# A change to a kernel

A Trainium2 kernel in Tile for eight cores. Each change is traced through the code before it is run; then its result is given, and at the end why.

## The inputs

From the reference program:

~~~python
D_MODEL = 2048
BATCH = 1
SEQ = 256
DEPTH = 1
CHUNK = 64
NORM_EPS = 1e-6
GDN_HEADS = 8
GDN_HEAD_DIM = 128
GDN_WIDTH = GDN_HEADS * GDN_HEAD_DIM
GDN_CONV = 4
ATT_HEADS = 8
ATT_HEAD_DIM = 128
ATT_WIDTH = ATT_HEADS * ATT_HEAD_DIM
ATT_LEFT_CHUNKS = 8
BAND = (ATT_LEFT_CHUNKS + 1) * CHUNK
REL_MAX = 256
REL_SIZE = REL_MAX + CHUNK
D_FF = 5504
IN_SPLIT = (GDN_WIDTH, GDN_WIDTH, GDN_WIDTH, GDN_WIDTH, GDN_HEADS, GDN_HEADS,
            ATT_WIDTH, ATT_WIDTH, ATT_WIDTH, D_MODEL, D_MODEL)
IN_WIDTH = sum(IN_SPLIT)
kernel_name = "hybrid_gdn_chunkattn_macaron_block"
_drawn_inputs = setup_float32
def setup_float32(seed: int = 0) -> dict:
    key = jax.random.key(0)
    ks = jax.random.split(key, 24)
    f32 = jnp.float32
    L = DEPTH
    nrm = lambda k, shape, fan_in: jax.random.normal(k, shape, f32) * (fan_in ** -0.5)
    gain = lambda k, shape: 1.0 + 0.02 * jax.random.normal(k, shape, f32)
    dt = jnp.exp(jax.random.uniform(ks[8], (L, GDN_HEADS), f32, math.log(1e-3), math.log(1e-1)))
    return {
        "x": jax.random.normal(ks[0], (BATCH, SEQ, D_MODEL), f32),
        "ffn1_norm": gain(ks[1], (L, D_MODEL)),
        "ffn1_w_gate": nrm(ks[2], (L, D_MODEL, D_FF), D_MODEL),
        "ffn1_w_up": nrm(ks[3], (L, D_MODEL, D_FF), D_MODEL),
        "ffn1_w_down": nrm(ks[4], (L, D_FF, D_MODEL), D_FF),
        "mix_norm": gain(ks[5], (L, D_MODEL)),
        "w_in": nrm(ks[6], (L, D_MODEL, IN_WIDTH), D_MODEL),
        "gdn_conv": nrm(ks[7], (L, GDN_CONV, 3 * GDN_WIDTH), GDN_CONV),
        "gdn_A_log": jnp.log(jax.random.uniform(ks[9], (L, GDN_HEADS), f32, 1.0, 16.0)),
        "gdn_dt_bias": dt + jnp.log(-jnp.expm1(-dt)),
        "gdn_out_norm": gain(ks[10], (L, GDN_HEAD_DIM)),
        "att_q_norm": gain(ks[11], (L, ATT_HEAD_DIM)),
        "att_k_norm": gain(ks[12], (L, ATT_HEAD_DIM)),
        "att_rel_bias": 0.1 * jax.random.normal(ks[13], (L, ATT_HEADS, REL_SIZE), f32),
        "w_branch_gdn": nrm(ks[14], (L, GDN_WIDTH, D_MODEL), GDN_WIDTH),
        "w_branch_att": nrm(ks[15], (L, ATT_WIDTH, D_MODEL), ATT_WIDTH),
        "w_out": nrm(ks[16], (L, D_MODEL, D_MODEL), D_MODEL),
        "ffn2_norm": gain(ks[17], (L, D_MODEL)),
        "ffn2_w_gate": nrm(ks[18], (L, D_MODEL, D_FF), D_MODEL),
        "ffn2_w_up": nrm(ks[19], (L, D_MODEL, D_FF), D_MODEL),
        "ffn2_w_down": nrm(ks[20], (L, D_FF, D_MODEL), D_FF),
    }
def setup_float32(seed=0):
    import zlib
    import numpy as np
    out = dict(_drawn_inputs(seed))
    spreads = {}
    factors = {'ffn1_norm': 5.903,
     'mix_norm': 5.132,
     'gdn_out_norm': 8.0,
     'att_q_norm': 8.0,
     'att_k_norm': 8.0,
     'att_rel_bias': 29.238,
     'ffn2_norm': 22.304}
    for name, (base, spread) in spreads.items():
        noise = np.random.default_rng([zlib.crc32(name.encode()), seed]).standard_normal(out[name].shape)
        drawn = base * np.exp(spread * noise) if base else spread * noise
        out[name] = __import__('jax').numpy.asarray(drawn.astype(out[name].dtype))
    for name, factor in factors.items():
        out[name] = (out[name] * factor).astype(out[name].dtype)
    return out
def setup_inputs():
    return {k: jnp.asarray(v).astype(jnp.bfloat16) for k, v in setup_float32(0).items()}
~~~

## The kernel

This version passes the check below. Parts that the changes do not touch are left out, as marked.

~~~python
import ml_dtypes
import numpy as np
import concourse.bass as bass
from concourse import mybir
F32 = mybir.dt.float32
BF = mybir.dt.bfloat16
H16 = mybir.dt.float16
ACT = mybir.ActivationFunctionType
OP = mybir.AluOpType
AX = mybir.AxisListType
ALL = ("core_a", "core_b", "hbm")
T = 256
EPS = 1e-6
NF = 5
TAIL = 48
def input_shard_spec():
    col = (None, None, ALL)
    return {
        "ffn1_w_gate": col, "ffn1_w_up": col, "ffn1_w_down": col,
        "ffn2_w_gate": col, "ffn2_w_up": col, "ffn2_w_down": col,
        "w_branch_gdn": col, "w_branch_att": col, "w_out": col,
        "mix_norm": (None, ALL), "ffn2_norm": (None, ALL),
        "gdn_A_log": (None, ALL), "gdn_dt_bias": (None, ALL),
        "att_rel_bias": (None, ALL, None),
    }
def _tables():
    sel = np.zeros((8, 128, 2), np.float32)
    for p in range(8):
        for r in range(8):
            sel[p, r * 16 + p, 0] = 1
            sel[p, r * 16 + 8 + p, 1] = 1
    return sel
def kernel(tc, ins, outs):
    nc = tc.nc
    PE, DVE, SC, GP, SP = nc.tensor, nc.vector, nc.scalar, nc.gpsimd, nc.sync
    G = [list(range(8))]
# ... lines 37 to 41 left out
    with contextlib.ExitStack() as es:
        sb = es.enter_context(tc.sbuf_pool(name="sb", bufs=1))
        ps = es.enter_context(tc.psum_pool(name="ps", bufs=1))
        def S(shape, dt, name, tag=None, bufs=None):
            kw = {}
            if tag:
                kw["tag"] = tag
            if bufs:
                kw["bufs"] = bufs
            return sb.tile(shape, dt, name=name, **kw)
        cnt = [0]
        def acc():
            cnt[0] += 1
            return ps.tile([128, 2, T], F32, name=f"acc{cnt[0]}", tag="acc", bufs=4)
        def misc(shape=(128, 512), dt=F32):
            cnt[0] += 1
            return ps.tile(list(shape), dt, name=f"misc{cnt[0]}", tag="misc", bufs=3)
        def att(shape=(128, 512), dt=F32):
            cnt[0] += 1
            return ps.tile(list(shape), dt, name=f"att{cnt[0]}", tag="att", bufs=1)
        C = {"order": True}
        def pe(i):
            if C["order"]:
                dep(i, C.get("pe"), False)
                C["pe"] = i
            return i
        def mm(o, l, r, start, stop):
            return pe(PE.matmul(o, l, r, start=start, stop=stop))
        def mma(o, l, r, start, stop):
            return pe(PE.matmul(o, l, r, start=start, stop=stop, skip_group_check=True))
        def tr(o, i, ident):
            return pe(PE.transpose(o, i, ident))
        def dep(ins, on, sync=True):
            if on is not None:
                tc.add_manual_dep(ins.ins, on.ins.name, mybir.DependencyInfo(
                    mybir.DependencyClass.Sync if sync else mybir.DependencyClass.NoSync,
                    mybir.DependencyReason.DATA), reason="order")
        flight = []
        def load(dst, src, kb, on=None, window=2048, **kw):
            i = SP.dma_start(out=dst, in_=src, **kw)
            dep(i, on)
            tot = kb
            for j_, k_ in reversed(flight):
                if tot + k_ > window:
                    dep(i, j_)
                    break
                tot += k_
            flight.append((i, kb))
            return i
# ... lines 91 to 94 left out
        def load_x(q):
            SP.dma_start(out=xtt[:, :, q * 512:(q + 1) * 512],
                         in_=ins["x"][0, :, q * 512:(q + 1) * 512].rearrange("(t p) c -> p t c", p=128))
        load_x(0)
        SP.dma_start(out=n1r[:], in_=ins["ffn1_norm"][0, :].rearrange("(k p) -> k p", p=128))
        MC = [(0, 384), (384, 304)]
        def load_gu(pre, i, nm, on=None, split=4, window=2048):
            o, n = MC[i]
            w = S([128, 16, n], BF, f"{pre}{nm}{i}", tag=f"w{nm}{i}")
            k = 16 // split
            parts = []
            for q in range(split):
                parts.append(lambda on=on, q=q: load(w[:, q * k:(q + 1) * k, :], ins[f"{pre}_w_{nm}"][0, q * k * 128:(q + 1) * k * 128, o:o + n]
                                              .rearrange("(k p) c -> p k c", p=128), 4 * n // split, on, window))
            return w, parts
        def issue(parts):
            for f in parts:
                f()
        def load_d(pre, p, on=None, window=2048):
            v = ins[f"{pre}_w_down"][0].rearrange("(r f) c -> f r c", r=8)
            if p < NF:
                w = S([128, 8, 256], BF, f"{pre}dn{p}", tag=f"wdn{p}")
                load(w[:], v[p * 128:p * 128 + 128], 512, on, window)
                return w
            w = S([128, 3, 256], BF, f"{pre}dn{p}", tag=f"wdn{p}")
            vt = ins[f"{pre}_w_down"][0].rearrange("(r f) c -> r f c", r=8)
            for b in range(3):
                load(w[:, b, :], vt[:, 640 + b * 16:656 + b * 16, :], 64, on, window)
            return w
        K = {}
        def consts():
# ... lines 126 to 135 left out
            SP.dma_start(out=wab[:], in_=ins["w_in"][0][bass.ds(pid * 256, 256), 4096:4112].rearrange("(k p) c -> p k c", p=128))
            K.update(xo=xo, cwr=cwr, wab=wab)
        def consts_late():
            sel = S([128, 2], BF, "sel")
# ... lines 140 to 150 left out
            SP.dma_start(out=Hb[:], in_=bass.AP(rel, 64, [[1, 128], [1, 128]]))
            K.update(sel=sel, alog=alog, dtb=dtb, Ha=Ha, Hb=Hb)
        wg1, wu1 = [], []
        for i in range(2):
# ... lines 155 to 165 left out
        win = ins["w_in"][0]
        segs = {"gq": 0, "gk": 1024, "gv": 2048, "gz": 3072, "aq": 4112, "ak": 5136, "av": 6160}
        wi = {}
        xo = K["xo"]
        def load_seg(n, on=None, half=None):
            if n not in wi:
                if n == "av":
                    pr = S([128, 2, 16, 128], BF, "wi_vz", tag="wi_vz")
                    wi["av"], wi["gz"] = pr[:, 0], pr[:, 1]
                else:
                    wi[n] = S([128, 16, 128], BF, "wi_" + n, tag="wi_" + n)
            ks = slice(0, 16) if half is None else slice(half * 4, half * 4 + 4)
            load(wi[n][:, ks, :], win[ks.start * 128:ks.stop * 128, bass.ds(pid * 128 + segs[n], 128)]
                 .rearrange("(k p) c -> p k c", p=128), 1024 if half is None else 256, on)
        def load_gate(n, o, parts=1):
            w = S([128, 16, 256], BF, "wi_" + n)
            m = 16 // parts
            for q in range(parts):
                load(w[:, q * m:(q + 1) * m, :], win[q * m * 128:(q + 1) * m * 128, bass.ds(pid * 256 + o, 256)]
                     .rearrange("(k p) c -> p k c", p=128), 1024 // parts)
            wi[n] = w
        wbr = {}
        def load_br(n, on=None):
            if not wbr:
                C["wbr"] = S([128, 2, 8, 256], BF, "wbr", tag="wup1")
            w = C["wbr"][:, len(wbr)]
            load(w, ins["w_branch_" + n][0].rearrange("(h p) c -> p h c", p=128), 512, on)
            wbr[n] = w
        idb = S([128, 128], BF, "idb")
        GP.memset(idb[:], 1.0)
        GP.affine_select(out=idb[:], in_=idb[:], pattern=[[-1, 128]], compare_op=OP.is_equal, fill=0.0, base=0,
                         channel_multiplier=1)
        idf_t = S([128, 128], F32, "idf")
# ... lines 199 to 211 left out
        def split(hi, lo, src):
            DVE.tensor_copy(out=hi, in_=src)
            return DVE.tensor_tensor(out=lo, in0=src, in1=hi, op=OP.subtract)
        LN = lambda o, i, scale=1.0: sact(out=o, in_=i, func=ACT.Ln, bias=epsc[:], scale=scale)
        def rs(o, i, scale, tmp):
            LN(tmp, i, scale)
            return sact(out=o, in_=tmp, func=ACT.Exp, scale=-0.5)
        def sigmoid(v, src):
            sact(out=v, in_=src, func=ACT.Exp, scale=-1.0)
            sact(out=v, in_=v, func=ACT.Ln, bias=onesf[:, 0:1])
            sact(out=v, in_=v, func=ACT.Exp, scale=-1.0)
        tab = {"pre": None}
        def table(name, after=None):
            i = SC.preload_act_table_set(name)
            dep(i, after, False)
            tab["pre"] = i
        def sact(**kw):
            i = SC.activation(**kw)
            dep(i, tab["pre"], False)
            return i
        tn = ["L128", "L64", "U64", "L32", "U32", "Ld", "Ud", "caus", "J"]
        masks = S([128, len(tn), 128], BF, "masks")
        M = {n: masks[:, i, :] for i, n in enumerate(tn)}
        def make_masks():
            def asel(v, pattern, op, base, cm):
                GP.affine_select(out=v, in_=v, pattern=pattern, compare_op=op, fill=0.0, base=base, channel_multiplier=cm)
            GP.memset(masks[:, 0:5, :], 0.0)
            GP.memset(masks[:, 5:9, :], 1.0)
# ... lines 240 to 292 left out
        def x_sq(q):
            for t in range(2):
                i = sact(out=junk[:], in_=xtt[:, t, q * 512:(q + 1) * 512], func=ACT.Square, accum_out=ssq4[:, t, q:q + 1])
                dep(i, C.get("eva"), False)
                C["eva"] = i
        def x_stats():
            ssq0 = S([128, 2], F32, "ssq0")
            DVE.tensor_reduce(out=ssq0[:], in_=ssq4[:], axis=AX.X, op=OP.add)
            tm0 = S([128, 2], F32, "tm0")
            last_exp = rs(rs0[:], ssq0[:], 1.0 / 2048, tm0[:])
            split(rsh[:, 0], rsh[:, 1], rs0[:])
            table("silu_and_others", last_exp)
        def x_bcast():
            p = misc()
            for t in range(2):
                for s in range(2):
                    mma(p[:, t * 128:(t + 1) * 128], rsh[:, s, t:t + 1].to_broadcast([128, 128]), idb[:],
                        t == 0 and s == 0, s == 1)
            DVE.tensor_copy(out=rbc1[:], in_=p[:, 0:256])
        def ffn_up(pre, wg, wu, rhs_of, halves, rbc, cc, recvs, acts, after=None, mid=None):
            banks, started = {}, set()
            for gi_, ms in enumerate(((0, 1, 2), (3, 4, 5))):
# ... lines 315 to 376 left out
                for m in ms:
# ... lines 378 to 383 left out
                    DVE.tensor_tensor(out=g[:], in0=gp, in1=rbc[0:n], op=OP.mult)
                    C["silu"] = sact(out=g[:], in_=g[:], func=ACT.Silu)
                    DVE.tensor_tensor(out=u[:], in0=up, in1=rb, op=OP.mult)
                    C["evd"] = fin_ = DVE.tensor_tensor(out=a[:], in0=g[:], in1=u[:], op=OP.mult)
# ... lines 388 to 393 left out
        def act_tiles(pre):
            return [S([128, 8 if m < 5 else 3, T], BF, f"{pre}act{m}", tag=f"act{m}") for m in range(6)]
# ... lines 396 to 401 left out
        def coll(shared, n):
            with tc.collective(replica_groups=G, shared_outs=[s_[:] for s_ in shared], sems=n) as cc:
                C["cc"], C["s"] = cc, list(cc.sems)
                yield cc
        cs = es.enter_context(contextlib.ExitStack())
        def open_coll(shared, n):
            cs.close()
            return cs.enter_context(coll(shared, n))
        def send(dst, src, pat="R p f -> S p R f"):
            s = C["s"].pop()
            d = dst if isinstance(dst, bass.AP) else dst[:]
            inc = C["cc"].remote_dma_broadcast_einops(d, src if isinstance(src, bass.AP) else src[:], remote_sem=s, repeat=pat)
            C["cc"].wait_inc(s, inc, acquire=[d])
        wg2, wu2, wd2 = [None] * 2, [None] * 2, [None] * 6
        if True:
            cc = open_coll(acts1 + [x1t, st1, abg], 10)
            recvs = [C["s"].pop() for _ in range(6)]
            def after1(m, on):
                if m >= 3:
                    wd1[m] = load_d("ffn1", m, on, 2048)
                if m == 5:
                    load_seg("gk")
            x_part(0)
            ffn_up("f1", wg1, wu1, lambda kt, h: hT[:, kt, :], [None], rbc1, cc, recvs, acts1, after1)
            consts_late()
            load_seg("gq", None, 0)
            sel, alog, dtb, cwr, Ha, Hb, wab = [K[n] for n in ("sel", "alog", "dtb", "cwr", "Ha", "Hb", "wab")]
            table("natural_log_exp_and_others", C["silu"])
            pn = misc((128, 7), BF)
            tr(pn[:], nrow[:], idb[0:7, 0:7])
# ... lines 432 to 442 left out
            tr(pcw[:], cwr[:], idb[0:12, 0:12])
            DVE.tensor_copy(out=cwf[:].rearrange("p s k -> p (s k)"), in_=pcw[:])
            yb = [acc(), acc()]
            for p, j in ((0, 0), (0, 1), (1, 0), (1, 1), (2, 0), (2, 1), (3, 0), (3, 1), (4, 0), (5, 0), (4, 1), (5, 1)):
                for r in range(8 if p < 5 else 3):
                    mma(yb[j][:, 0, :], wd1[p][:, r, j * 128:(j + 1) * 128], acts1[p][:, r, :],
                        p == 0 and r == 0, p == 5 and r == 2)
            dgt = S([128, 2048], BF, "dgt", tag="wdn0")
            dg = dgt[:].rearrange("p (a b) -> p a b", b=128)
            for s in range(3):
                for k in range(4):
                    DVE.tensor_scalar(out=dg[:, s * 4 + k, :], in0=idb[:], scalar1=cwf[:, s, k:k + 1], scalar2=None, op0=OP.mult)
            def keep_warm(n):
                p = att()
                for _ in range(n):
                    mm(p[:, 0:256], onesb[:], masks[:, 0:2, :], start=True, stop=True)
            def residual_send(pre, yb, coef, base, normf, xall, st, with_ab=None, after=None):
                xT = base
                wc = S([128, 2], F32, pre + "wc")
                DVE.tensor_scalar(out=wc[:], in0=normf, scalar1=coef, scalar2=None, op0=OP.mult)
                xw = [S([128, T], F32, pre + f"xw{j}", tag="ffg", bufs=2) for j in range(2)]
                for j in range(2):
                    DVE.tensor_scalar(out=xw[j][:], in0=base[:, j, :], scalar1=normf[:, j:j + 1], scalar2=None,
                                      op0=OP.mult)
                pay = [S([128, T], BF, pre + f"pay{j}", tag=f"pay{j}") for j in range(2)]
                sq = S([128, 2, T], BF, pre + "sq", tag="sq")
                sp_ps = misc()
                if with_ab is not None:
                    ab_ps = misc()
                for j in range(2):
                    pi = DVE.scalar_tensor_tensor(out=pay[j][:], in0=yb[j][:, 0, :], scalar=wc[:, j:j + 1],
                                                  in1=xw[j][:], op0=OP.mult, op1=OP.add)
                    send(xall[j], pay[j])
                    if j == 1:
                        for i in (1, 2):
                            load_seg("gq", pi, i)
                    DVE.scalar_tensor_tensor(out=xT[:, j, :], in0=yb[j][:, 0, :], scalar=coef, in1=base[:, j, :],
                                             op0=OP.mult, op1=OP.add)
                    sact(out=sq[:, j, :], in_=xT[:, j, :], func=ACT.Square)
                    if j == 1:
                        keep_warm(3)
                    mma(sp_ps[:, 0:256], onesb[:], sq[:, j, :], j == 0, j == 1)
                    if with_ab is not None:
                        mma(ab_ps[0:16, 0:256], with_ab[:, j, :], pay[j][:], j == 0, j == 1)
                ss = S([1, 2, T], BF, pre + "ss", tag="ss")
                split(ss[:, 0], ss[:, 1], sp_ps[0:1, 0:256])
                send(st, ss, "R p h f -> S (R h p) f")
                if with_ab is not None:
                    abp = S([16, 2, T], BF, pre + "abp")
                    pi = split(abp[:, 0], abp[:, 1], ab_ps[0:16, 0:256])
                    send(abg, abp, "R p h f -> S (R p) h f")
                between()
                if after:
                    after(1, pi)
                return xT
            def stats(st, rbc, on):
                p = misc()
                dep(mm(p[:, 0:256], onesb[0:16, :], st, start=True, stop=True), on, False)
                C["exp"] = rs(rbc, p[:, 0:256], 1.0 / 2048, rbc)
            def stats_col(pre, st):
                p = misc()
                for t in range(2):
                    mm(p[:, t:t + 1], st[:, t * 128:(t + 1) * 128], onesb[0:16, 0:1], start=True, stop=True)
                tm = S([128, 2], F32, pre + "tm")
                rc = S([128, 2], F32, pre + "rc")
                rs(rc[:], p[:, 0:2], 1.0 / 2048, tm[:])
                return rc
            def after_x1(j, on):
                load_seg("gq", on, 3)
                load_gate("ga", 9232, 4)
                load_seg("gv")
                load_seg("aq")
            bA = acc()
            def between():
                for r in range(8):
                    mma(bA[:, 0, :], wi["gk"][:, 2 * r, :], x1all[0][:, r, :], r == 0, False)
            x1T = residual_send("x1", yb, 0.5, xoT, nmixf, x1all, st1, wab, after_x1)
            for n in ("ak", "av", "gz"):
                load_seg(n)
            load_gate("gg", 7184)
            wo = S([128, 16, 256], BF, "wo")
            load_br("att")
            load_br("gdn")
            load(wo[:], ins["w_out"][0].rearrange("(k p) c -> p k c", p=128), 1024)
            g0, g0p = load_gu("ffn2", 0, "gate", None, 4, 2048)
            u0, u0p = load_gu("ffn2", 0, "up", None, 4, 2048)
            wg2[0], wu2[0] = g0, u0
            opened = set()
            H = [slice(0, 128), slice(128, 256)]
            def first(bank):
                st = bank.name not in opened
                opened.add(bank.name)
                return st
            def proj(bank, h, w, j, rs_=range(8)):
                for r in rs_:
                    mma(bank[:, h, :], w[:, 2 * r + j, :], x1all[j][:, r, :], first(bank), j == 1 and r == 7)
            def projv(bank, h, w, j, t):
                for r in range(8):
                    mma(bank[:, h, H[t]], x1all[j][:, r, H[t]], w[:, 2 * r + j, :], first(bank), j == 1 and r == 7)
            units, done = [], set()
            def unit(name, size, fn):
                units.append((name, size, fn))
            def fill(n):
                while n > 0 and units:
                    name, size, fn = units.pop(0)
                    fn()
                    done.add(name)
                    n -= size
            def need(name):
                while name not in done:
                    assert units, name
                    fill(1)
            B = {}
            def bank(n):
                if n not in B:
                    B[n] = acc()
                return B[n]
            def proj_units(n, bn, h):
                for j in range(2):
                    for x in range(2):
                        unit(f"{n}{j}{x}", 4, lambda j=j, x=x: proj(bank(bn), h, wi[n], j, range(4 * x, 4 * x + 4)))
            AR = {}
            dsz = {F32: 4, BF: 2, H16: 2}
            def arena(name, tag, nbytes):
                AR[name] = [S([128, nbytes // 2], BF, "ar_" + name, tag=tag), 0, nbytes]
            def V(name, dt, *shape):
                if name not in AR:
                    arena(name, "wi_" + name, 4096)
                t_, o, cap = AR[name]
                n = int(np.prod(shape))
                nb = n * dsz[dt]
                assert o + nb <= cap, (name, o, nb, cap)
                AR[name][1] = o + nb
                v = t_[:, o // 2:(o + nb) // 2]
                if dt is not BF:
                    v = v.bitcast(dt)
                if len(shape) == 2:
                    v = v.rearrange("p (a b) -> p a b", b=shape[1])
                elif len(shape) == 3:
                    v = v.rearrange("p (a b c) -> p a b c", b=shape[1], c=shape[2])
                return v
            T_ = {}
            def att_norm():
                aqk = V("gq", F32, 2, 256)
                DVE.tensor_tensor(out=aqk, in0=B["C"][:], in1=rbc2[:].unsqueeze(1).to_broadcast([128, 2, T]), op=OP.mult)
                asq = V("gv", BF, 512)
                sact(out=asq, in_=aqk.rearrange("p s t -> p (s t)"), func=ACT.Square)
                T_.update(aqk=aqk, asq=asq)
            def att_norm2():
                p = att()
                mm(p[:], onesb[:], T_["asq"], start=True, stop=True)
                arn = V("gq", F32, 2, 256)
                arnf = arn.rearrange("p s t -> p (s t)")
                rs(arnf, p[:], 1.0 / 128, arnf)
                wqf = S([128, 2], F32, "wqf")
                DVE.tensor_scalar(out=wqf[:, 0:1], in0=nf[:, 4:5], scalar1=float(128 ** -0.5), scalar2=None, op0=OP.mult)
                DVE.tensor_copy(out=wqf[:, 1:2], in_=nf[:, 5:6])
                aqh = V("gk", H16, 2, 256)
                for s in range(2):
                    DVE.scalar_tensor_tensor(out=aqh[:, s, :], in0=T_["aqk"][:, s, :], scalar=wqf[:, s:s + 1],
                                             in1=arn[:, s, :], op0=OP.mult, op1=OP.mult)
                T_["aqh"] = aqh
            def att_v():
                vtok = S([128, 2, 128], H16, "vtok", tag="ffa3")
                for t in range(2):
                    DVE.tensor_scalar(out=vtok[:, t, :], in0=B["A"][:, 1, H[t]], scalar1=rc2[:, t:t + 1],
                                      scalar2=None, op0=OP.mult)
                T_["vtok"] = vtok
            def att_scores():
                aqh = T_["aqh"]
                p = att()
                sc = [p[:, 0:128], p[:, 128:384]]
                mma(sc[0], aqh[:, 0, H[0]], aqh[:, 1, H[0]], True, False)
                mma(sc[0], Ha[:], Jb, False, True)
                mma(sc[1], aqh[:, 0, H[1]], aqh[:, 1, :], False, False)
                mma(sc[1][:, H[0]], Hb[:], Jb, False, True)
                mma(sc[1][:, H[1]], Ha[:], Jb, False, True)
                T_["prb"] = []
                for qt in range(2):
                    nm = S([128, 1], F32, f"nm{qt}")
                    DVE.tensor_reduce(out=nm[:], in_=sc[qt], axis=AX.X, op=OP.max, negate=True)
                    l = S([128, 1], F32, f"l{qt}")
                    pr = V("gk", F32, (qt + 1) * 128)
                    sact(out=pr, in_=sc[qt], func=ACT.Exp, bias=nm[:], accum_out=l[:])
                    DVE.reciprocal(out=l[:], in_=l[:])
                    prb = S([128, (qt + 1) * 128], H16, f"prb{qt}")
                    DVE.tensor_scalar(out=prb[:], in0=pr, scalar1=l[:, 0:1], scalar2=None, op0=OP.mult)
                    T_["prb"].append(prb)
            def att_tr():
                pt = att((128, 3, 128), H16)
                for i, (qt, kb) in enumerate(((0, 0), (1, 0), (1, 1))):
                    tr(pt[:, i, :], T_["prb"][qt][:, H[kb]], idh)
                PT = S([128, 3, 128], H16, "PT")
                DVE.tensor_copy(out=PT[:], in_=pt[:])
                T_["PT"] = PT
            def att_out():
                vtok, PT = T_["vtok"], T_["PT"]
                p = att()
                mma(p[:, 0:128], vtok[:, 0, :], PT[:, 0, :], True, True)
                mma(p[:, 128:256], vtok[:, 0, :], PT[:, 1, :], False, False)
                mma(p[:, 128:256], vtok[:, 1, :], PT[:, 2, :], False, True)
                oatt = S([128, T], BF, "oatt", tag="ffa0")
                i = DVE.tensor_copy(out=oatt[:], in_=p[:, 0:256])
                send(oatt_all, oatt)
                g0p[0](i)
                u0p[0](i)
            def z_gate():
                zf = V("gv", F32, 256)
                DVE.tensor_tensor(out=zf, in0=B["D"][:, 0, :], in1=rbc2[:], op=OP.mult)
                ze = V("gv", F32, 256)
                sigmoid(ze, zf)
                DVE.scalar_tensor_tensor(out=zf, in0=zf, scalar=nf[:, 6:7], in1=ze, op0=OP.mult, op1=OP.mult)
                T_["zf"] = zf
            def gate_mm(h, n, c, j):
                b = bank("G" + n)[:].rearrange("p a (b t) -> p (a b) t", t=128)
                s = 2 * h + c
                for r in range(8):
                    mma(b[:, s, :], wi[n][:, 2 * r + j, c * 128:c * 128 + 128], x1all[j][:, r, H[h]], first(bank("G" + n)),
                        j == 1 and r == 7)
            gates = {}
            def gate_fin(n, h):
                s_ = V("aq", F32, 2, 128)
                DVE.tensor_tensor(out=s_, in0=B["G" + n][:, :, H[h]] if n == "ga" else
                                  B["G" + n][:, h, :].rearrange("p (b t) -> p b t", t=128),
                                  in1=rbc2[:, H[h]].unsqueeze(1).to_broadcast([128, 2, 128]), op=OP.mult)
                sigmoid(s_, s_)
                gates[n, h] = s_
            def ga_part(c, q):
                b = bank("Gga")
                for r in (2 * q, 2 * q + 1):
                    for j in range(2):
                        mma(b[:, c, :], wi["ga"][:, 2 * r + j, c * 128:c * 128 + 128], x1all[j][:, r, :], first(b),
                            j == 1 and r == 7)
            proj_units("gq", "B", 0)
            for q in range(4):
                for c in range(2):
                    unit(f"ga{c}{q}", 4, lambda c=c, q=q: ga_part(c, q))
            proj_units("gv", "B", 1)
            proj_units("aq", "C", 0)
            proj_units("ak", "C", 1)
            unit("A1", 0, att_norm)
            for j in range(2):
                for t in range(2):
                    unit(f"av{j}{t}", 4, lambda j=j, t=t: projv(bank("A"), 1, wi["av"], j, t))
                    if (j, t) == (0, 1):
                        unit("A2", 2, att_norm2)
            unit("A3", 0, att_v)
            unit("ga0", 0, lambda: gate_fin("ga", 0))
            proj_units("gz", "D", 0)
            units.insert(-3, ("A4", 3, att_scores))
            for h in range(2):
                for c in range(2):
                    for j in range(2):
                        unit(f"gg{h}{c}{j}", 4, lambda h=h, c=c, j=j: gate_mm(h, "gg", c, j))
            for a_, b_, n_, f_ in (("A5", "gg001", 2, att_tr), ("z", "gg001", 0, z_gate), ("A6", "gg011", 2, att_out)):
                units.insert([u[0] for u in units].index(b_), (a_, n_, f_))
            B["A"] = bA
            opened.add(bA.name)
            proj(bA, 0, wi["gk"], 1)
            rbc2 = S([128, T], F32, "rbc2")
            stats(st1[:], rbc2[:], None)
            for i in range(6):
                arena(f"s{i}", f"act{i}", 4096)
            arena("big", "big8a", 8192)
            nA = S([128, 1], F32, "nA")
            sact(out=nA[:], in_=alog[:], func=ACT.Exp)
            bsct = S([128, 2048], BF, "bsct", tag="wdn1")
            bscf = bsct[:]
            xp = bscf[:, 0:3 * (4 + T)].rearrange("p (s t) -> p s t", s=3)
            DVE.memset(xp[:, :, 0:4], 0.0)
            y = {}
            cps = {}
            src = {"q": (0, "B", 0), "k": (1, "A", 0), "v": (2, "B", 1)}
            def conv_in(n):
                s, b, h = src[n]
                DVE.tensor_tensor(out=xp[:, s, 4:4 + T], in0=B[b][:, h, :], in1=rbc2[:], op=OP.mult)
            def conv(n):
                s = src[n][0]
                cps[n] = misc()
                o = cps[n][:, 0:256]
                for k in range(4):
                    mma(o, dg[:, s * 4 + k, :], xp[:, s, k + 1:k + 1 + T], k == 0, k == 3)
            def silu(n):
                o = cps[n][:, 0:256]
                e = V("big", F32, 256)
                sigmoid(e, o)
                y[n] = V("s3", H16, 256)
                DVE.tensor_tensor(out=y[n], in0=e, in1=o, op=OP.mult)
            qk = {}
            sqs = bscf[:, 784:784 + 512]
            def l2sq(n):
                sq_ = sqs[:, 0:256] if n == "k" else sqs[:, 256:512]
                sact(out=sq_, in_=y[n], func=ACT.Square)
                return sq_
            def l2n(n, sq_):
                p = misc()
                mm(p[:, 0:256], onesb[:], sq_, start=True, stop=True)
                rn = V("big", F32, 256)
                LN(rn, p[:, 0:256])
                if n == "q":
                    sact(out=rn, in_=rn, func=ACT.Exp, scale=-0.5, bias=lnq[:])
                else:
                    sact(out=rn, in_=rn, func=ACT.Exp, scale=-0.5)
                qk[n] = V("s3", H16, 256)
                DVE.tensor_tensor(out=qk[n], in0=y[n], in1=rn, op=OP.mult)
            conv_in("k")
            rc2 = stats_col("s1", st1)
            psm = misc()
            for t in range(2):
                for s in range(2):
                    mma(psm[:, t * 2:t * 2 + 2], abg[:, s, t * 128:(t + 1) * 128], sel[:], t == 0 and s == 0, s == 1)
            oatt_all = S([128, 8, T], BF, "oatt_all", tag="of0")
            ogdn_all = S([128, 2, 8, 128], BF, "ogdn_all", tag="of1")
            mall = S([128, 2, 8, 2, 128], BF, "mall", tag="wgate1")
            x2all = S([128, 2, 8, 2, 128], BF, "x2all", tag="xa")
            st2 = S([16, 2, 128], BF, "st2", tag="stx")
            open_coll([oatt_all, ogdn_all, mall, x2all, st2], 9)
            need("gq01")
            conv("k")
            abc = S([128, 2, 2], F32, "abc")
            for t in range(2):
                DVE.tensor_scalar(out=abc[:, :, t], in0=psm[:, t * 2:t * 2 + 2], scalar1=rc2[:, t:t + 1], scalar2=None, op0=OP.mult)
            af, bfv = abc[:, 0, :], abc[:, 1, :]
            zz = S([128, 2], F32, "zz")
            DVE.tensor_scalar(out=zz[:], in0=af, scalar1=dtb[:, 0:1], scalar2=None, op0=OP.add)
            za = S([128, 2], F32, "za")
# ... lines 769 to 776 left out
            sigmoid(beta[:], bfv)
            silu("k")
            sq_ = l2sq("k")
            need("gq11")
            fill(4)
            conv_in("q")
            U = M["caus"]
            gcs = S([128, 2, 2], BF, "gcs")
# ... lines 785 to 791 left out
            pg = misc()
            fill(4)
            for t in range(2):
                for s in range(2):
# ... lines 796 to 798 left out
                mm(pg[:, 256 + t * 128:384 + t * 128], betah[:, t:t + 1].to_broadcast([128, 128]), idh, start=True, stop=True)
            pgG = pg[:, 0:256].rearrange("p (t i) -> p t i", t=2)
            pgB = pg[:, 256:512].rearrange("p (t i) -> p t i", t=2)
            bc2 = lambda m: m.unsqueeze(1).to_broadcast([128, 2, 128])
            d32 = V("s0", F32, 2, 128)
            for t in range(2):
                sact(out=d32[:, t, :], in_=pgG[:, t, :], func=ACT.Abs, scale=-1.0, bias=Gc[:, t:t + 1])
            E = V("s0", H16, 2, 128)
            sact(out=E, in_=d32, func=ACT.Exp, scale=-1.0)
            bU = V("s1", H16, 2, 128)
            DVE.tensor_tensor(out=bU, in0=pgB, in1=bc2(M["Ud"]), op=OP.mult)
            bL = V("s1", H16, 2, 128)
            for t in range(2):
                DVE.tensor_scalar(out=bL[:, t, :], in0=M["Ld"], scalar1=beta[:, t:t + 1], scalar2=None, op0=OP.mult)
            EM, Lm = {}, {}
            for o, a_ in (("L", bL), ("U", bU)):
                EM[o + "d"] = V("s1", H16, 2, 128)
                DVE.tensor_tensor(out=EM[o + "d"], in0=a_, in1=E, op=OP.mult)
            fill(8)
            l2n("k", sq_)
            need("ga13")
            kT = qk["k"]
            pk = misc()
            for t in range(2):
                ts = slice(t * 128, (t + 1) * 128)
                mm(pk[:, ts], kT[:, ts], kT[:, ts], start=True, stop=True)
            kkv = pk[:, 0:256].rearrange("p (t i) -> p t i", t=2)
            fill(8)
            conv("q")
            for s in range(2):
                mma(psm[:, 10:11], onesb[:], gcs[:, s, 0:1], s == 0, s == 1)
            silu("q")
            sq_ = l2sq("q")
            PW = [V("s4", H16, 2, 2, 128) for _ in range(2)]
            XX = [V("s4", H16, 2, 2, 128) for _ in range(2)]
            DVE.tensor_tensor(out=PW[0][:, 0], in0=kkv, in1=EM["Ld"], op=OP.mult)
            DVE.tensor_tensor(out=PW[0][:, 1], in0=kkv, in1=EM["Ud"], op=OP.mult)
            kks = V("s5", H16, 2, 128)
            SC.copy(out=kks, in_=kkv)
            bc4 = idh.unsqueeze(1).unsqueeze(1).to_broadcast([128, 2, 2, 128])
            DVE.tensor_tensor(out=XX[0], in0=bc4, in1=PW[0], op=OP.subtract)
            eT = V("s2", H16, 2, 128)
            DVE.tensor_tensor(out=eT, in0=E, in1=pgB, op=OP.mult)
            eL = V("s2", H16, 2, 128)
            for t in range(2):
                DVE.tensor_scalar(out=eL[:, t, :], in0=E[:, t, :], scalar1=beta[:, t:t + 1], scalar2=None, op0=OP.mult)
            def lm(n):
                for o, a_ in (("L", eL), ("U", eT)):
                    if n + o == "128U":
                        continue
                    EM[o + n] = V("s1" if n != "64" else "s0", H16, 2, 128)
                    GP.tensor_tensor(out=EM[o + n], in0=a_, in1=bc2(M[o + n]), op=OP.mult)
                    Lm[o + n] = V("s5", H16, 2, 128)
                    GP.tensor_tensor(out=Lm[o + n], in0=kks, in1=EM[o + n], op=OP.mult)
            def prod(lev, lhs, rhs):
                p = misc()
                pv = p[:].rearrange("p (s t i) -> p s t i", s=2, t=2)
                for sd in range(2):
                    for t in range(2):
                        mm(pv[:, sd, t], lhs[:, 1 - sd, t], rhs[:, sd, t], start=True, stop=True)
                return pv
            def power(lev):
                pv = prod(lev, PW[lev % 2], PW[lev % 2])
                for sd in range(2):
                    SC.copy(out=PW[(lev + 1) % 2][:, sd], in_=pv[:, sd])
            def accum(lev):
                pv = prod(lev, PW[lev % 2], XX[(lev + 1) % 2])
                DVE.tensor_tensor(out=XX[lev % 2], in0=pv, in1=XX[(lev + 1) % 2], op=OP.add)
            power(0)
            lm("32")
            need("gv11")
            conv_in("v")
            fill(4)
            conv("v")
            power(1)
            accum(1)
            silu("v")
            fill(8)
            l2n("q", sq_)
            qT = qk["q"]
            power(2)
            fill(4)
            accum(2)
            fill(8)
            accum(3)
            lm("64")
            lm("128")
            cT = V("s2", H16, 2, 128)
            GP.tensor_tensor(out=cT, in0=E, in1=bc2(M["caus"]), op=OP.mult)
            eG1 = V("s0", H16, 128)
            sact(out=eG1, in_=pgG[:, 1, :], func=ACT.Exp)
            kd0 = S([128, 1], F32, "kd0")
            DVE.tensor_tensor(out=kd0[:], in0=psm[:, 10:11], in1=Gc[:, 0:1], op=OP.subtract)
            sact(out=kd0[:], in_=kd0[:], func=ACT.Exp)
            beG = S([128, 1], F32, "beG")
            sact(out=beG[:], in_=Gc[:, 1:2], func=ACT.Exp)
            DVE.tensor_tensor(out=beG[:], in0=beG[:], in1=beta[:, 1:2], op=OP.mult)
            fill(8)
            Tm, Tt = XX[1][:, 0], XX[1][:, 1]
            AqT = None
            for n in ("32", "64", "128"):
                last = n == "128"
                X = V("big", H16, 2, 128)
                p = misc()
                pv = p[:, 0:256].rearrange("p (t i) -> p t i", t=2)
                for t in range(2):
                    mm(pv[:, t], Lm["L" + n][:, t, :], Tt[:, t, :], start=True, stop=True)
                DVE.tensor_scalar(out=X, in0=pv, scalar1=-1.0, scalar2=None, op0=OP.mult)
                if not last:
                    Y = V("big", H16, 2, 128)
                    p2 = misc()
                    pv2 = p2[:, 0:256].rearrange("p (t i) -> p t i", t=2)
                    for t in range(2):
                        mm(pv2[:, t], Lm["U" + n][:, t, :], Tm[:, t, :], start=True, stop=True)
                    sact(out=Y, in_=pv2, func=ACT.Copy, scale=-1.0)
                fill(4)
                nT = V("s3", H16, 2, 128)
                p = misc()
                pv = p[:, 0:256].rearrange("p (t i) -> p t i", t=2)
                for t in range(2):
                    mm(pv[:, t], Tm[:, t, :], X[:, t, :], start=True, stop=True)
                DVE.tensor_tensor(out=nT, in0=pv, in1=Tt, op=OP.add)
                if not last:
                    nM = V("s2", H16, 2, 128)
                    p2 = misc()
                    pv2 = p2[:, 0:256].rearrange("p (t i) -> p t i", t=2)
                    for t in range(2):
                        mma(pv2[:, t], idh, Tm[:, t, :], t == 0, False)
                    for t in range(2):
                        mma(pv2[:, t], Tt[:, t, :], Y[:, t, :], False, True)
                    SC.copy(out=nM, in_=pv2)
                    Tm = nM
                Tt = nT
                fill(8)
                if n == "64":
                    p = misc((128, 512), H16)
                    for t in range(2):
                        tr(p[:, t * 128:(t + 1) * 128], kT[:, t * 128:(t + 1) * 128], idh)
                        tr(p[:, 256 + t * 128:384 + t * 128], y["v"][:, t * 128:(t + 1) * 128], idh)
                    kdec0 = V("s0", H16, 128)
                    DVE.tensor_scalar(out=kdec0, in0=p[:, 0:128], scalar1=kd0[:, 0:1], scalar2=None, op0=OP.mult)
                    vb0 = V("s0", H16, 128)
                    DVE.tensor_scalar(out=vb0, in0=p[:, 256:384], scalar1=beta[:, 0:1], scalar2=None, op0=OP.mult)
                    vk1 = V("s5", H16, 2, 128)
                    DVE.tensor_scalar(out=vk1[:, 0, :], in0=p[:, 384:512], scalar1=beta[:, 1:2], scalar2=None, op0=OP.mult)
                    DVE.tensor_scalar(out=vk1[:, 1, :], in0=p[:, 128:256], scalar1=beG[:, 0:1], scalar2=None, op0=OP.mult)
            u0 = V("s2", H16, 128)
            p0 = misc()
            mm(p0[:, 0:128], Tt[:, 0, :], vb0, start=True, stop=True)
            uw1 = V("s2", H16, 2, 128)
            p1 = misc()
            mm(p1[:, 0:256], Tt[:, 1, :], vk1, start=True, stop=True)
            DVE.tensor_copy(out=u0, in_=p0[:, 0:128])
            SC.copy(out=uw1, in_=p1[:, 0:256].rearrange("p (t i) -> p t i", t=2))
            qg1 = V("s0", H16, 128)
            DVE.tensor_tensor(out=qg1, in0=qT[:, 128:256], in1=eG1, op=OP.mult)
            pq = misc()
            for t in range(2):
                ts = slice(t * 128, (t + 1) * 128)
                mm(pq[:, ts], kT[:, ts], qT[:, ts], start=True, stop=True)
            AqT = V("s1", H16, 2, 128)
            DVE.tensor_tensor(out=AqT, in0=pq[:, 0:256].rearrange("p (t i) -> p t i", t=2), in1=cT, op=OP.mult)
            fill(4)
            S1 = V("s5", H16, 128)
            p0 = misc()
            mm(p0[:, 0:128], kdec0, u0, start=True, stop=True)
            po = [misc(), None]
            mma(po[0][:, 0:128], u0, AqT[:, 0, :], True, True)
            HT = V("s5", H16, 128)
            p1 = misc()
            mm(p1[:, 0:128], uw1[:, 1, :], AqT[:, 1, :], start=True, stop=True)
            SC.copy(out=S1, in_=p0[:, 0:128])
            DVE.tensor_tensor(out=HT, in0=qg1, in1=p1[:, 0:128], op=OP.subtract)
            need("z")
            zf = T_["zf"]
            osq = S([128, T], BF, "osq", tag="ffa2")
            orn = V("gk", F32, 256)
            oz = V("gv", F32, 256)
            og = [S([128, 128], BF, f"og{h}", tag=f"ffa{1 + 3 * h}") for h in range(2)]
            def gdn_out(h):
                sact(out=osq[:, H[h]], in_=po[h][:, 0:128], func=ACT.Square)
                DVE.tensor_tensor(out=oz[:, H[h]], in0=po[h][:, 0:128], in1=zf[:, H[h]], op=OP.mult)
            def gdn_out2(h):
                pn2 = misc()
                mm(pn2[:, 0:128], onesb[:], osq[:, H[h]], start=True, stop=True)
                rs(orn[:, H[h]], pn2[:, 0:128], 1.0 / 128, orn[:, H[h]])
                i = DVE.tensor_tensor(out=og[h][:], in0=oz[:, H[h]], in1=orn[:, H[h]], op=OP.mult)
                send(ogdn_all[:, h], og[h])
                return i
            gdn_out(0)
            fill(4)
            po[1] = misc()
            mma(po[1][:, 0:128], uw1[:, 0, :], AqT[:, 1, :], True, False)
            mma(po[1][:, 0:128], S1, HT, False, True)
            gdn_out2(0)
            gdn_out(1)
            fill(4)
            ogi = gdn_out2(1)
            g0p[1](ogi)
            need("gg011")
            gate_fin("gg", 0)
        x1w = [S([128, T], F32, f"x1w{j}", tag="ffg", bufs=2) for j in range(2)]
        for j in range(2):
            DVE.tensor_scalar(out=x1w[j][:], in0=x1T[:, j, :], scalar1=nf2f[:, j:j + 1], scalar2=None, op0=OP.mult)
        mg = [S([128, 2, 128], BF, f"mg{h}", tag=f"mgfo{h}") for h in range(2)]
        def br_att(h):
            b = acc()
            for j in range(2):
                for r in range(8):
                    mma(b[:, j, 0:128], wbr["att"][:, r, j * 128:(j + 1) * 128], oatt_all[:, r, H[h]], first(b), r == 7)
            t1[h] = V("ak", F32, 2, 128)
            DVE.tensor_tensor(out=t1[h], in0=b[:, :, 0:128], in1=gates["ga", h], op=OP.mult)
        def br_gdn(h):
            b = acc()
            bv = b[:, :, 0:128]
            for j in range(2):
                for r in range(8):
                    mma(bv[:, j, :], wbr["gdn"][:, r, j * 128:(j + 1) * 128], ogdn_all[:, h, r, :], first(b), r == 7)
            t_ = V("ak", F32, 2, 128)
            DVE.tensor_tensor(out=t_, in0=bv, in1=gates["gg", h], op=OP.mult)
            i = DVE.tensor_tensor(out=mg[h][:], in0=t_, in1=t1[h], op=OP.add)
            send(mall[:, h].rearrange("p r j t -> p r (j t)"), mg[h][:].rearrange("p j t -> p (j t)"))
            return i
        t1 = [None, None]
        if True:
            br_att(0)
            fill(8)
            gate_fin("ga", 1)
            mgi = br_gdn(0)
            need("gg111")
            gate_fin("gg", 1)
            u0p[1](mgi)
# ... lines 1031 to 1036 left out
            def x2_tok(t):
                p = misc()
                pv = p[:, 0:256].rearrange("p (j c) -> p j c", j=2)
                for j in range(2):
                    tr(pv[:, j, :], x2T[:, j, H[t]], idf)
                DVE.tensor_copy(out=x2k[:, t], in_=pv)
# ... lines 1043 to 1069 left out
            def x2_ss(h):
                sp_ps = misc()
                for j in range(2):
                    mma(sp_ps[:, 0:128], onesb[:], sqh[h][:, j, :], j == 0, j == 1)
                ss = S([1, 2, 128], BF, f"x2ss{h}", tag=f"ss{h}")
                split(ss[:, 0], ss[:, 1], sp_ps[0:1, 0:128])
                send(st2[:, h, :], ss, "R p s f -> S (R s p) f")
# ... lines 1077 to 1084 left out
            def rhs2(kt, h):
                return x2all[:, :, kt // 2, kt % 2, :] if h is None else x2all[:, h, kt // 2, kt % 2, :]
            def mid(on, m):
                if m < 2:
                    x2_ss(m)
                    return
                stats(st2[:].rearrange("r h t -> r (h t)"), rbc3[:], on)
                table("silu_and_others", C["exp"])
            fin = S([128, 2, 2048], BF, "fin", tag="wi_vz")
            acts2 = act_tiles("f2")
            def second():
                cc = open_coll(acts2 + [fin], 9)
                return cc, [C["s"].pop() for _ in range(6)], acts2
# ... lines 1098 to 1100 left out
        for i, (t, c0, n) in enumerate(pieces):
# ... lines 1102 to 1107 left out
            DVE.scalar_tensor_tensor(out=fo[:], in0=yb[:, 0, 0:n], scalar=0.5,
                                     in1=x2k[:, t].rearrange("p j c -> p (j c)")[:, c0:c0 + n], op0=OP.mult, op1=OP.add)
            f_ = fin[:, t].rearrange("p (r c) -> p r c", c=256)
            send(f_[:, :, c0:c0 + n], fo)
            if c0 + n == 256:
                SP.dma_start(out=out[0, t * 128:(t + 1) * 128, :], in_=fin[:, t])
~~~

## The check

Each version is built for the chip and then run in the instruction-level simulator with its race detector on. The run must end, and the outputs must be finite and agree with the reference within bounds. A version can fail by a data race, a semaphore race, a deadlock, NaN or inf, wrong values, a read of memory that it has not written, or a refusal by the build. The simulator fills memory that was never written with NaN and refuses most reads of bytes that still belong to an earlier tile. Tile gives a tile its slot at its first write; tiles of one tag take their slots in the order in which the code first writes them, while other ready work may be reordered; a deadlock over slots is found when the kernel is built. The race detector takes semaphore waits and drains, with what follows from them, as order. Queue order serves between TensorE's matmuls and transposes, except in the row-tile case below; on another engine it does not order a compute instruction's write after an earlier compute instruction's read, whatever the distance. It also counts as data races, when nothing orders them, two engines on one PSUM bank and 32-partition quadrant, reads included; two matmuls from different row tiles of one tiling mode into one bank and quadrant; and two Pool instructions in which different Q7 cores both read or both write the same 16 partitions, the cores being counted from each operand's start partition. A wait on an engine's compute instruction covers its earlier compute instructions. Most reads of SBUF or PSUM bytes last written under another tensor's name are refused, padding included.

## Change 1, to the kernel above

~~~diff
--- before.py
+++ after.py
@@ -510,14 +510,13 @@
             def after_x1(j, on):
                 load_seg("gq", on, 3)
                 load_gate("ga", 9232, 4)
-                load_seg("gv")
                 load_seg("aq")
             bA = acc()
             def between():
                 for r in range(8):
                     mma(bA[:, 0, :], wi["gk"][:, 2 * r, :], x1all[0][:, r, :], r == 0, False)
             x1T = residual_send("x1", yb, 0.5, xoT, nmixf, x1all, st1, wab, after_x1)
-            for n in ("ak", "av", "gz"):
+            for n in ("ak", "av", "gv", "gz"):
                 load_seg(n)
             load_gate("gg", 7184)
             wo = S([128, 16, 256], BF, "wo")
@@ -677,25 +676,23 @@
             for q in range(4):
                 for c in range(2):
                     unit(f"ga{c}{q}", 4, lambda c=c, q=q: ga_part(c, q))
-            proj_units("gv", "B", 1)
             proj_units("aq", "C", 0)
             proj_units("ak", "C", 1)
             unit("A1", 0, att_norm)
             for j in range(2):
                 for t in range(2):
                     unit(f"av{j}{t}", 4, lambda j=j, t=t: projv(bank("A"), 1, wi["av"], j, t))
-                    if (j, t) == (0, 1):
-                        unit("A2", 2, att_norm2)
             unit("A3", 0, att_v)
+            proj_units("gv", "B", 1)
             unit("ga0", 0, lambda: gate_fin("ga", 0))
             proj_units("gz", "D", 0)
-            units.insert(-3, ("A4", 3, att_scores))
             for h in range(2):
                 for c in range(2):
                     for j in range(2):
                         unit(f"gg{h}{c}{j}", 4, lambda h=h, c=c, j=j: gate_mm(h, "gg", c, j))
-            for a_, b_, n_, f_ in (("A5", "gg001", 2, att_tr), ("z", "gg001", 0, z_gate), ("A6", "gg011", 2, att_out)):
-                units.insert([u[0] for u in units].index(b_), (a_, n_, f_))
+            for n_, b_, z_, f_ in (("A2", "av10", 2, att_norm2), ("A4", "gv10", 3, att_scores), ("A5", "gz01", 2, att_tr),
+                                   ("A6", "gz11", 2, att_out), ("z", "gg001", 0, z_gate)):
+                units.insert([u[0] for u in units].index(b_), (n_, z_, f_))
             B["A"] = bA
             opened.add(bA.name)
             proj(bA, 0, wi["gk"], 1)
@@ -866,13 +863,9 @@
                 DVE.tensor_tensor(out=XX[lev % 2], in0=pv, in1=XX[(lev + 1) % 2], op=OP.add)
             power(0)
             lm("32")
-            need("gv11")
-            conv_in("v")
-            fill(4)
-            conv("v")
+            fill(8)
             power(1)
             accum(1)
-            silu("v")
             fill(8)
             l2n("q", sq_)
             qT = qk["q"]
@@ -930,6 +923,12 @@
                     Tm = nM
                 Tt = nT
                 fill(8)
+                if n == "32":
+                    need("gv11")
+                    conv_in("v")
+                    fill(4)
+                    conv("v")
+                    silu("v")
                 if n == "64":
                     p = misc((128, 512), H16)
                     for t in range(2):
~~~

### Trace

1. The hunks, in diff order.
 - Hunk 1, `after_x1`: drops `load_seg("gv")`. The later loop becomes `("ak", "av", "gv", "gz")`. Touched: tile `wi_gv` (tag `wi_gv`, 128x16x128 bf16 = 4096 bytes per partition) and the `flight` window.
 - Hunk 2, units: the four `gv` units move from after `ga` to after `A3`. A2 goes before `av10`, A4 before `gv10`, A5 before `gz01`, A6 before `gz11`, and z before `gg001`. Touched: PSUM tag `acc` (banks A, B, C, D, Gga, Ggg), PSUM tag `att`, and the arenas `gq`, `gk`, `gv`.
 - Hunk 3, after `lm("32")`: `need("gv11")`, `conv_in("v")`, `fill(4)`, `conv("v")` and `silu("v")` go, and `fill(8)` comes.
 - Hunk 4, in the level loop: the same five calls return under `if n == "32"`, after `fill(8)`.

2. Hunk 1, the load. `load_seg` makes `wi["gv"]` with `tag="wi_" + n`, and `load` writes it. The call now sits in the loop after `residual_send`, still ahead of every unit in the code. Its 16 k-blocks come in one DMA with `half` None, so every byte that `proj` reads has been written under that name. The `flight` sum uses the same 1024 per segment, so only the order of dependencies on earlier loads changes. All of these target DMAs issued before. This hunk closes.

3. Hunk 2, the resulting list: gq00, gq01, gq10, gq11; eight ga parts; aq00..aq11; ak00..ak11; A1; av00; av01; A2; av10; av11; A3; gv00; gv01; A4; gv10; gv11; ga0; gz00; A5 before gz01; gz01; gz10; A6 before gz11; gz11; gg000; z before gg001; and so on. `fill` and `need` both pop index 0, so emission follows this list whatever their arguments are. The names `av10`, `gv10`, `gz01`, `gz11` and `gg001` all exist when the inserts run.

4. Which bytes does A1 write? `att_norm` has `asq = V("gv", BF, 512)`. `V` finds no `gv` in `AR` on its first call and runs `arena(name, "wi_" + name, 4096)`, that is `S([128, 2048], BF, "ar_gv", tag="wi_gv")`. The pool is `sb` with `bufs=1`, so tag `wi_gv` has one slot, first written by the load of `wi["gv"]`. `ar_gv` is the second tile of that tag, and its first write is A1's `sact(out=asq, ..., func=ACT.Square)`. The printed `arena` calls make only `s0`..`s5` and `big`; `gv` gets no slot of its own. The byte sum agrees with the sharing: asq 1024, zf 1024, ze 1024 and oz 1024 fill 4096.

5. When does the slot come free? A tile is released after all its accessors. The readers of `wi["gv"]` are the `proj` calls of gv00, gv01, gv10 and gv11: `mma(bank[:, h, :], w[:, 2 * r + j, :], ...)`, 4 matmuls per unit, 16 in all. In the old list these stood before `aq`, hence before A1. In the new list they stand after A3. So A1's Square on ScalarE must wait for matmuls emitted later. Could that merely delay A1?

6. Test that against the consumer. A2 is `mm(p[:], onesb[:], T_["asq"], start=True, stop=True)`, a TensorE instruction that reads `asq`. Both `mm` and `mma` go through `pe`, which, with `C["order"]` true, runs `dep(i, C.get("pe"), False)` and sets `C["pe"] = i`. Every TensorE instruction is therefore tied behind the previous one in emission order. The chain from A2 runs: A2's matmul, av10 (4), av11 (4), gv00 (4), gv01, A4's scores, gv10, gv11. The gv matmuls cannot be placed before A2's matmul.

7. The cycle: Square (write of `ar_gv`) needs the slot of `wi_gv`; the slot needs gv11's last matmul; that matmul is chained behind A2's matmul; A2's matmul needs Square's output. Does anything cut it? `C["order"]` is set to True in `C = {"order": True}`, and no printed line sets it otherwise. Freely reordering the gv matmuls would need that chain gone. Several left-out ranges lie between; they are not guessed at, and the diff touches none of them.

8. A second path meets the same wait. A4 reads `T_["aqh"]`, made from `arn`, which comes from A2's PSUM output. A4 precedes gv10 in the same TensorE chain. Even with A2's own edge aside, gv10 and gv11 stand behind A4, which depends through A2 on `asq`. The loop closes twice.

9. Other arenas, for comparison. `aqk` takes `wi_gq`, whose readers gq00..gq11 come before A1. `aqh` takes `wi_gk`, last read by `proj(bA, 0, wi["gk"], 1)` before any unit. `gate_fin("ga", 0)` takes `wi_aq` after the aq units. Only `gv` had its readers moved past the arena's first write.

10. PSUM `acc`: each tile is 2x256 fp32 = 2048 bytes, one bank, with four slots. A, B, Gga and C fill them; D is next and takes C's slot once A1's read by DVE is done; Ggg can follow in A's slot after `att_v`. B stays open for gv and `conv_in("v")` without starving either. `first(bank)` gives `start` on gq's first matmul only; gv's columns in half 1 then have clear bits and overwrite, as the Trainium skill's PSUM page describes for matmuls without `first_mm`. That holds.

11. Hunks 3 and 4. `y["v"]` is first read in the `n == "64"` transposes, after the moved `silu("v")`. Arena s3 holds the same eight 512-byte views (y and qk of k and q, y of v, three nT) = 4096 bytes, only in another order. `conv_in("v")` reads B half 1 after `need("gv11")`. The values would be right if execution reached them.

12. Weighing. The loads, bank reuse and moved convolution hold on the printed lines. The move of the gv units behind A1 and A2 leaves `asq` waiting for a slot whose last readers are chained behind the reader of `asq`. That is certain on every schedule which keeps the `pe` chain, and it is a slot cycle, found when the kernel is built. The forecast is a deadlock.

Verdict before the run: it deadlocks (chance of passing: 3 in 100).

### Result

The version deadlocked.

~~~text
concourse.bass_interp.DeadlockException: Deadlock detected!
Tile ar_gv_1003 (needed by I-1004, InstActivation from kernel.py::229) is waiting for a slot of tag 'wi_gv' of pool 'sb' (bufs=1); all of that tag's slots are held by wi_gv_741.
If the tiles on a line above must be live at the same time, raise bufs= for their tag or give some of them another tag.
Core 0, ins I-1042, InstMatmult from kernel.py::69 deadlocked waiting for instruction I-1004, InstActivation from kernel.py::229 to complete in instruction I-1042
Core 0, ins I-1043, InstActivation from kernel.py::229 deadlocked waiting for instruction I-1042, InstMatmult from kernel.py::69 to complete in instruction I-1043
Core 0, ins I-1044, InstActivation from kernel.py::229 deadlocked waiting for instruction I-1043, InstActivation from kernel.py::229 to complete in instruction I-1044
Core 0, ins I-1049, InstTensorScalarPtr from kernel.py::601 deadlocked waiting for instruction I-1044, InstActivation from kernel.py::229 to complete in instruction I-1049
Core 0, ins I-1050, InstTensorScalarPtr from kernel.py::601 deadlocked waiting for instruction I-1044, InstActivation from kernel.py::229 to complete in instruction I-1050
Core 0, ins I-1051, InstMatmult from kernel.py::71 deadlocked waiting for instruction I-1042, InstMatmult from kernel.py::69 to start in instruction I-1051
Core 0, ins I-1052, InstMatmult from kernel.py::71 deadlocked waiting for instruction I-1051, InstMatmult from kernel.py::71 to start in instruction I-1052
Core 0, ins I-1053, InstMatmult from kernel.py::71 deadlocked waiting for instruction I-1052, InstMatmult from kernel.py::71 to start in instruction I-1053
Core 0, ins I-1055, InstMatmult from kernel.py::71 deadlocked waiting for instruction I-1
~~~

## Trying a fix

Step 7's cycle: I-1004 is A1's Square into ar_gv_1003, wi_gv_741 holds the slot, and I-1042 is A2's matmul. The list is cut. The asq view needs a slot free before A1: gk's, whose arena has room if orn swaps to gv.

~~~diff
--- before.py
+++ after.py
@@ -585,5 +585,5 @@
                 aqk = V("gq", F32, 2, 256)
                 DVE.tensor_tensor(out=aqk, in0=B["C"][:], in1=rbc2[:].unsqueeze(1).to_broadcast([128, 2, T]), op=OP.mult)
-                asq = V("gv", BF, 512)
+                asq = V("gk", BF, 512)
                 sact(out=asq, in_=aqk.rearrange("p s t -> p (s t)"), func=ACT.Square)
                 T_.update(aqk=aqk, asq=asq)
@@ -972,5 +972,5 @@
             zf = T_["zf"]
             osq = S([128, T], BF, "osq", tag="ffa2")
-            orn = V("gk", F32, 256)
+            orn = V("gv", F32, 256)
             oz = V("gv", F32, 256)
             og = [S([128, 128], BF, f"og{h}", tag=f"ffa{1 + 3 * h}") for h in range(2)]
~~~

The last matmuls on wi_gk precede every unit, so A1 can write ar_gk. The arena gv is then first written by zf, after gv11. Both moved views take 1024 bytes: gk stays at 3584 and gv at 4096 on the printed lines. The later convolution meets free misc slots, and D and Ggg reuse C's and A's banks. The remaining risk is a left-out line or a fault that the build stop hid. Chance of passing: 88 in 100.

The patched version passed the check.

The run confirms that `asq` in the `gk` arena and `orn` in the `gv` arena remove the deadlock, and that nothing behind it fails the check; the patched version was not run on a chip. The patch cures the fault and gives up no part of the change. It adds no storage: the two views swap arenas at equal size. The swap of `orn` was not tested alone, and no other printed place needs mending.

## Why change 1 failed

The rule comes from the code and the check: a tag with `bufs=1` has one slot, and a new tile's first write waits for every reader of the old tile. That write must therefore not feed a TensorE instruction that `pe` chains ahead of one of those readers. Before the change, the gv units stood in front of A1, so the slot was free in time.

On a chip. The build stops while the instructions are being ordered, so no program exists and nothing reaches a chip.

The trace in hindsight. The forecast was right. Steps 4 to 7 decided it and hold, except for one count in step 6 that is false if read as matmuls: `projv` runs `for r in range(8)`, so av10 and av11 emit 8 matmuls each, and the 4 is only the size passed to `unit`. The order of the chain does not change.

Step 7 rested on `C["order"]` staying true across left-out lines; the chained "to start" waits in the message settle that doubt. Step 8's second path through A4 agrees with the code, but the printed part of the message does not name A4.

The patched version keeps the moved gv units and the moved convolution, so its pass agrees with what steps 2, 10 and 11 closed.

To carry over. When work units are moved later, list every tile that takes over their operand's one-slot tag, and check that its first write does not feed an instruction chained ahead of the moved readers.
